# A change to a kernel

A Trainium2 kernel in raw Bass. Each change is traced through the code before it is run; then its result is given, and at the end why.

## The inputs

From the reference program:

~~~python
D_MODEL = 1024
BATCH = 1
SEQ = 256
DEPTH = 1
N_MEM = 256
HEAD_DIM = 64
FOX_HEADS = D_MODEL // HEAD_DIM
FOX_W = FOX_HEADS * HEAD_DIM
SB_HEADS = D_MODEL // HEAD_DIM
SB_W = SB_HEADS * HEAD_DIM
LRU_W = D_MODEL
LRU_BLOCKS = D_MODEL // HEAD_DIM
LRU_BW = LRU_W // LRU_BLOCKS
LRU_CONV = 4
LRU_C = 8.0
MEM_HEADS = 4
MEM_HD = D_MODEL // MEM_HEADS
MEM_W = MEM_HEADS * MEM_HD
N_BRANCH = 4
BRANCH_W = D_MODEL
D_FF = ((8 * D_MODEL // 3 + 255) // 256) * 256
FFN_CONV = 3
Q_BLOCK = 128
EPS = 1e-6
N_IN = 3 * FOX_W + FOX_HEADS + 2 * LRU_W + 3 * SB_W + MEM_W + N_BRANCH * D_MODEL
DEPTH_2 = 2
GRID_W = 64
CTX_LEN = 256
N_HEADS = 8
N_KV_HEADS = 2
HEAD_DIM_2 = 128
Q_PER_KV = N_HEADS // N_KV_HEADS
ROPE_THETA = 10000.0
GLA_HEADS = 4
GLA_DK = D_MODEL // 2 // GLA_HEADS
GLA_DV = D_MODEL // GLA_HEADS
GLA_RANK = 16
GLA_TAU = 16.0
GLA_CHUNK = 64
CONV_CH = D_MODEL
CONV_WIDTH = 31
D_FF_2 = -(-8 * D_MODEL // (3 * 256)) * 256
ALPHA = (2.0 * DEPTH_2) ** 0.25
def setup_inputs(seed=0):
    out = dict(first_inputs(seed))
    for name, value in second_inputs(seed + 1).items():
        if name != "x":
            out[name + "_2"] = value
    return out
def setup_inputs(seed=0):
    import zlib
    import numpy as np
    out = dict(_drawn_inputs(seed))
    spreads = {}
    factors = {'attn_norm_g': 6.676,
     'mem_norm_g': 8.0,
     'fox_q_norm_g': 8.0,
     'fox_k_norm_g': 8.0,
     'lru_conv_b': 5.65,
     'lru_b_a': 8.0,
     'lru_b_x': 8.0,
     'mem_q_norm_g': 8.0,
     'mem_k_norm_g': 8.0,
     'b_gate': 8.0,
     'ffn_norm_g': 4.93,
     'ffn_conv_b': 8.0,
     'ctx_2': 8.0,
     'c_ctx_2': 8.0,
     'b_ada_2': 6.706,
     'q_norm_2': 8.0,
     'k_norm_2': 8.0,
     'w_att_o_2': 7.4,
     'gla_w_a2_2': 8.0,
     'gla_b_a_2': 8.0,
     'gla_norm_2': 8.0,
     'conv_b_dw_2': 8.0,
     'conv_ln_g_2': 8.0,
     'conv_ln_b_2': 8.0}
    for name, (base, spread) in spreads.items():
        noise = np.random.default_rng([zlib.crc32(name.encode()), seed]).standard_normal(out[name].shape)
        drawn = base * np.exp(spread * noise) if base else spread * noise
        out[name] = jnp.asarray(drawn.astype(out[name].dtype))
    for name, factor in factors.items():
        out[name] = (out[name] * factor).astype(out[name].dtype)
    return out
~~~

## The kernel

This version passes the check below. Parts that the changes do not touch are left out, as marked.

~~~python
from contextlib import ExitStack
import numpy as np
import concourse.bass as bass
from concourse import mybir
F32 = mybir.dt.float32
BF16 = mybir.dt.bfloat16
U32 = mybir.dt.uint32
ALU = mybir.AluOpType
ACT = mybir.ActivationFunctionType
AX = mybir.AxisListType.X
P = 128
D = 1024
KC = D // P
S = 256
T2 = 2 * S
CTX = slice(0, S)
XS = slice(S, T2)
D_FF = 2816
FT = D_FF // P
LAYERS = 2
EPS = 1e-6
ALPHA = (2.0 * LAYERS) ** 0.25
NEG = -2.0 ** 100
SLOTS = 8
# ... lines 25 to 30 left out
ACT_SET_SIGMOID = 2
# ... lines 32 to 39 stand in the diff
    return 0 if kind == "ln_mixer" else first_column(layer)
# ... lines 41 to 60 left out
    at, out = 0, {}
# ... lines 62 to 82 left out
class Tally:
    def __init__(self, nc, ctx, counted):
        self.nc, self.ctx, self.counted = nc, ctx, counted
        self.primed = set(counted.get("primed", {}))
        self.sems, self.seen = {}, {}
    def sem(self, name):
        if name not in self.sems:
# ... lines 90 to 97 stand in the diff
        self.attends = not kind.endswith("_first")
        self.projects = not kind.endswith("_last")
        self.now = plan[number - 1][2] if kind.endswith("_last") else turn
        self.next = 0 if kind.endswith("_first") else turn + 1
    def start(self, name):
        counts = self.tally.counted.get(name, {})
        base = int(name in self.tally.primed) + sum(self.plan[p][2] * n for p, n in counts.items() if p < self.number)
        return self.turn * counts.get(self.number, 0) + base
    def unit(self, name):
        return 16 if name.startswith("loaded") else 1
    def done(self, name, k=0):
        return self.tally.sem(name), (self.start(name) + (k + 1)) * self.unit(name)
    def before(self, name, k=0):
        if self.number == min(self.tally.counted.get(name, {self.number: 0})):
            self.tally.seen.setdefault("primed", {})[name] = 1
        return self.tally.sem(name), (self.start(name) + k) * self.unit(name)
    def earlier(self, name, k):
        counts = self.tally.counted.get(name, {})
        n = int(name in self.tally.primed) + sum(self.plan[p][2] * n for p, n in counts.items() if p < self.number)
        return self.tally.sem(name), max(1, n - k)
    def so_far(self, name):
# ... lines 119 to 126 stand in the diff
    with ExitStack() as ctx:
        tally = Tally(nc, ctx, counted)
        def sb(name, *shape):
            return ctx.enter_context(nc.sbuf_tensor(name, [P, *shape], F32))
        X = sb("X", KC, T2)
        H = sb("H", KC, T2)
        YG = sb("YG", 3 * KC * T2)
        MX = sb("MX", KC, T2)
        SQ = sb("SQ", KC, T2)
        WORK = sb("WORK", 6144)
        PR = sb("PR", N_PARAMS)
        CN = sb("CN", N_CONSTS)
# ... lines 139 to 146 stand in the diff
        Y1 = [YG[:, n * KC * S:(n + 1) * KC * S].rearrange("p (c t) -> p c t", c=KC) for n in range(4)]
        Y2 = [YG[:, n * KC * T2:(n + 1) * KC * T2].rearrange("p (c t) -> p c t", c=KC) for n in range(3)]
        G = YG[:, 0:FT * T2].rearrange("p (c t) -> p c t", c=FT)
        SQF = SQ[:, :, :].rearrange("p c t -> p (c t)")
        MXF = MX[:, :, :].rearrange("p c t -> p (c t)")
# ... lines 152 to 155 left out
        def work(at, *shape):
            n = int(np.prod(shape))
            v = WORK[:, at:at + n]
            if len(shape) == 2:
                v = v.rearrange("p (a b) -> p a b", a=shape[0])
            return v
# ... lines 162 to 180 left out
        block = ctx.enter_context(nc.Block())
        def run(engine, bodies, prologue=None, ahead=(), heads=None):
            for number, (kind, layer, turns, _) in enumerate(plan):
                if number and (kind, layer) not in ahead:
                    engine.wait_ge(tally.sem("phase_done"), WORKERS * number)
                if kind == "lru_in":
                    engine.wait_ge(tally.sem("late_inputs"), 48)
                if kind == "stick":
                    engine.wait_ge(tally.sem("strict_cast"), 1)
                if prologue is not None:
# ... lines 191 to 199 stand in the diff
                            body(Step(tally, plan, number, turn))
                engine.drain().then_inc(tally.sem("phase_done"), 1)
        def soft_max(dve, s, k, logits, segments):
            dve.wait_ge(*s.done("logits", k))
# ... lines 204 to 291 left out
        dist = work(3072, 2, T2)
        eq, ek = work(4096, T2), work(4608, T2)
# ... lines 294 to 308 left out
        conv_sg = work(1024, T2)
# ... lines 310 to 318 stand in the diff
        att_ks = [SQF[:, 1024:1536], work(2048, T2)]
# ... lines 320 to 328 left out
        up_s = work(0, 2, T2)
        up_c = work(1024, 2, T2)
# ... lines 331 to 335 left out
        EVEN, ODD = slice(0, KC, 2), slice(1, KC, 2)
        t_sum = [MXF[:, i * KC * P:(i + 1) * KC * P].rearrange("p (c t) -> p c t", c=KC // 2) for i in range(4)]
# ... lines 338 to 343 stand in the diff
            sp.dma_start(PR[:, lam], params[:, lam]).then_inc(tally.sem("lam_loaded"), 16)
            for h in range(2):
                sp.dma_start(X[:, 4 * h:4 * h + 4, XS], x_in[:, 4 * h:4 * h + 4, :]).then_inc(tally.sem(f"x_loaded{h}"), 16)
# ... lines 347 to 357 left out
                        sp.wait_ge(tally.sem("unit"), last_use[slot])
# ... lines 359 to 371 left out
                            sp.wait_ge(tally.sem("unit"), turn * n + (first - n + u + 1))
# ... lines 373 to 381 left out
        def _(pe):
# ... lines 383 to 419 left out
                m.then_inc(tally.sem("mem_variance"), 1)
# ... lines 421 to 429 stand in the diff
                    pe.wait_ge(*s.before(f"taken_out{k}"))
# ... lines 431 to 568 left out
            def up(s):
                cols = slice(S if s.plan[s.number][0] == "up1" else first_column(s.layer), T2)
                for j in range(2):
                    pe.wait_ge(*s.before(f"hidden{j}"))
                    for u in range(2):
                        if j == 0 and u == 0:
                            pe.wait_ge(*s.done("loaded0"))
                            for c in range(KC):
# ... lines 577 to 589 stand in the diff
                acc = [bank[3 * j][:, 0:n] for j in range(2)]
                top = [bank[3 * j + 1][:, 0:n] for j in range(2)]
                cross = [bank[3 * j + 2][:, 0:n] for j in range(2)]
                def product(out, w, b, first=False):
                    for c in range(KC // 2):
                        m = pe.matmul(out, w[:, c, :], b[:, c, :], start=first and c == 0, stop=c == KC // 2 - 1,
                                      skip_group_check=not first)
# ... lines 597 to 603 stand in the diff
                            normalised(s, c, c0)
# ... lines 605 to 608 left out
                pe.wait_ge(tally.sem("t_summed"), 4 * s.layer + 4)
# ... lines 610 to 631 left out
            def down(s):
                c0 = S if s.plan[s.number][0] == "down1" else first_column(s.layer)
                cols = slice(0, S) if s.plan[s.number][0] == "down1" else slice(c0, T2)
                for j in range(2):
                    pe.wait_ge(*s.before(f"added{j}"))
                    for q in range(3):
# ... lines 638 to 643 stand in the diff
                pe.wait_ge(*s.earlier("affine", (KC - 1 - c) * (2 if c0 == 0 else 1)))
            def layernorm(s):
                c0 = norm_column(s.plan[s.number][0], s.layer)
                kind = s.plan[s.number][0]
# ... lines 648 to 740 left out
            def gla(s):
# ... lines 742 to 746 left out
                for d in range(2):
                    m = pe.matmul(bank[4 + d][:, :], W[0][0:48, d, :], glr[0:48, :], start=True, stop=True)
# ... lines 749 to 755 stand in the diff
                        pe.wait_ge(*s.before("v_taken"))
# ... lines 757 to 816 left out
                for e in range(2):
                    pe.wait_ge(*s.done("r_taken", e))
                    es = slice(e * P, (e + 1) * P)
                    for c in active:
# ... lines 821 to 825 left out
                        if c != orderb[0]:
# ... lines 827 to 833 stand in the diff
                cols = slice(first_column(s.layer), T2)
# ... lines 835 to 843 left out
            run(pe, {"prepare": prepare, "fox": fox, "lru_in": lru_in,
                     "stick": stick,
                     "memory": memory, "merge1": merge1, "out1": out_tiles, "norm_ffn1": norm_ffn1, "up1": up,
# ... lines 847 to 853 stand in the diff
        def _(act):
# ... lines 855 to 860 left out
            def rsqrt(s, out_ap, mean_ap, tmp, factor=1.0, name="rstd", eps=EPS):
                act.activation(tmp, mean_ap, ACT.Ln, bias=eps).then_inc(*s.tick("act"))
                fence(s)
                act.activation(out_ap, tmp, ACT.Exp, scale=-0.5, bias=float(np.log(factor)))\
                   .then_inc(*s.tick(name))
# ... lines 866 to 877 left out
            def square_mem(c):
                act.wait_ge(tally.sem("mem_loaded"), 16)
                act.activation(SQ[:, c, CTX], MX[:, c, CTX], ACT.Square).then_inc(tally.sem("mem_squared"), 1)
            def mem_rstd():
                act.wait_ge(tally.sem("mem_variance"), 1)
                act.activation(tile_sum[:, CTX], bank[3][:, 0:S], ACT.Ln, bias=EPS).then_inc(tally.sem("mem_rstd"), 1)
# ... lines 884 to 890 stand in the diff
                act.activation(e, y, ACT.Abs).then_inc(*s.tick("act"))
# ... lines 892 to 898 stand in the diff
                    act.wait_ge(*s.before("variance"))
                act.activation(sq2[:, j, 0:width], bank[j][:, 0:width], ACT.Square).then_inc(*s.tick("qk_squared"))
# ... lines 901 to 1006 left out
            def norm_ffn1(s):
                for c in range(KC):
                    act.activation(SQ[:, c, XS], X[:, c, XS], ACT.Square).then_inc(*s.tick("squared"))
                act.wait_ge(*s.done("variance"))
                rsqrt(s, work(0, S), bank[0][:, 0:S], work(512, S))
            def up1(s):
# ... lines 1013 to 1019 stand in the diff
                    act.wait_ge(*s.before(f"{freed}{j}"))
                    act.activation(held[j][:, i, 0:n], bank[3 * j][:, 0:n], ACT.Copy).then_inc(*s.tick(f"{made}_held{j}"))
                def gate(j, half, made):
                    act.wait_ge(*s.done(f"{made}{j}"))
# ... lines 1024 to 1030 left out
                for j in range(2):
# ... lines 1032 to 1037 stand in the diff
            def layernorm(s, dest, scale, shift):
# ... lines 1039 to 1101 left out
            def gla(s):
# ... lines 1103 to 1156 left out
                for u in range(2):
                    act.wait_ge(*s.done("unit", 5 + u))
# ... lines 1159 to 1167 stand in the diff
                act.wait_ge(*s.before("glu"))
                act.activation(conv_sg[:, 0:n], bank[1][:, 0:n], ACT.Sigmoid).then_inc(*s.tick("glu_sig"))
                for b in range(2):
                    act.wait_ge(*s.done("unit", 2 + 2 * b))
                    act.wait_ge(*s.before(f"mixed{b}"))
                    act.activation(sg2[:, b, 0:n], bank[2 + 2 * b][:, 0:n], ACT.Sigmoid).then_inc(*s.tick(f"gate{b}"))
            bodies = {"prepare": prepare, "fox": fox, "lru_in": lru_in,
# ... lines 1175 to 1181 stand in the diff
                    "conv": ACT_SET_SIGMOID, "conv_norm": ACT_SET_LN_EXP, "post_mixer": ACT_SET_LN_EXP,
# ... lines 1183 to 1185 left out
        def _(dve):
            def link(s, instruction):
                instruction.then_inc(*s.tick("dve"))
                dve.wait_ge(*s.so_far("dve"))
            def prepare(s):
# ... lines 1191 to 1214 left out
# ... lines 1215 to 1221 stand in the diff
                for c in range(KC):
# ... lines 1223 to 1225 left out
                dve.wait_ge(tally.sem("mem_normed"), 1)
# ... lines 1227 to 1233 stand in the diff
                for k, rows in enumerate((slice(64, FW), slice(0, FW - 64))):
# ... lines 1235 to 1349 left out
                    o.then_inc(*s.tick("q_taken"))
# ... lines 1351 to 1369 stand in the diff
                    dve.wait_ge(*s.done("unit", 2 * n + 1))
                    dve.wait_ge(*s.done(f"gate{n}"))
# ... lines 1372 to 1375 left out
                    else:
                        link(s, dve.tensor_tensor(sg[:, n, 0:w], sg[:, n, 0:w], bank[2 * n + 1][:, 0:w], ALU.mult))
# ... lines 1378 to 1385 stand in the diff
                c0 = first_column(s.layer)
# ... lines 1387 to 1393 left out
            def out1(s):
                for u in range(4):
# ... lines 1396 to 1416 stand in the diff
                    o = dve.tensor_scalar(up_s[:, 0, part * S:(part + 1) * S], b[:, part * S - c0:(part + 1) * S - c0],
# ... lines 1418 to 1430 left out
            def down2(s):
# ... lines 1432 to 1442 stand in the diff
                    g = bank[2 * j]
# ... lines 1444 to 1451 left out
                    dve.wait_ge(*s.done(f"gate_sig{j}"))
                    link(s, dve.tensor_tensor(c[:, 0:S], c[:, 0:S], up_s[:, j, 0:S], ALU.mult))
# ... lines 1454 to 1462 stand in the diff
                t = [v[:, :, 0:n] for v in t_sum]
                b11, b12, b21, b22 = (H[:, rows, cols] for rows in (EVEN, ODD) for cols in (left, right))
                made = tally.sem("t_summed")
                dve.tensor_tensor(t[0], b11, b12, ALU.subtract).then_inc(made, 1)
                dve.wait_ge(made, 4 * layer + 1)
                dve.scalar_tensor_tensor(t[1], t[0], -1.0, b22, ALU.mult, ALU.subtract).then_inc(made, 1)
                dve.tensor_tensor(t[2], b22, b12, ALU.subtract).then_inc(made, 1)
# ... lines 1470 to 1475 stand in the diff
                def sum_weights(j):
                    a, b = W[j], W[2 + j]
                    made = f"w_summed{j}"
                    dve.wait_ge(*s.done(f"loaded{j}"))
# ... lines 1480 to 1491 left out
                def corner(j):
                    dve.wait_ge(*s.done("unit", j))
                    dve.wait_ge(*s.done(f"v3_held{j}"))
                    add(held[j][:, 3, 0:n], held[j][:, 2, 0:n], bank[3 * j + 2][:, 0:n]).then_inc(*s.tick(f"corner_taken{j}"))
                def gated(j, half):
                    c = up_c[:, j, half * n:(half + 1) * n]
# ... lines 1498 to 1508 stand in the diff
                def right_hidden(j):
                    c = gated(j, 1)
                    dve.wait_ge(*s.done(f"corner_taken{j}"))
                    dve.scalar_tensor_tensor(G[:, s.turn * 2 + j, c0 + n:T2], c, -1.0, held[j][:, 3, 0:n], ALU.mult, ALU.mult)\
                       .then_inc(*s.tick(f"hidden{j}"))
                for j in range(2):
                    sum_weights(j)
# ... lines 1516 to 1531 stand in the diff
                link(s, o)
            def layernorm(s):
# ... lines 1534 to 1591 left out
            def gla(s):
# ... lines 1593 to 1675 left out
                silu(0)
# ... lines 1677 to 1683 stand in the diff
                link(s, o)
# ... lines 1685 to 1723 left out
            run(dve, {"prepare": prepare, "fox": fox, "lru_in": lru_in,
                      "stick": stick, "memory": memory, "merge1": merge1, "out1": out1, "norm_ffn1": norm_ffn1,
# ... lines 1726 to 1732 stand in the diff
            for name in sorted(tally.primed):
                pool.nop().then_inc(tally.sem(name), 1)
            number = {kind: n for n, (kind, layer, _, _) in reversed(list(enumerate(plan)))}
# ... lines 1736 to 1746 stand in the diff
def unit(w, col, width=P):
    rows = w.shape[0]
    out = np.zeros((P, KC, P), np.float32)
    out[:, 0:rows // P, :] = w[:, col:col + P].reshape(rows // P, P, P).transpose(1, 0, 2)
    return out.reshape(P, KC * P)
def weight_stream(a):
# ... lines 1753 to 1778 left out
    for l in range(LAYERS):
# ... lines 1780 to 1782 left out
        glu, gate = r + 1024, r + 1024 + 2048
# ... lines 1784 to 1796 left out
        out += [unit(w, gate + 2 * D + i * P) for i in range(8)]
# ... lines 1798 to 1804 stand in the diff
# ... lines 1805 to 1812 left out
    for at in (0, 32, 64, 96):
# ... lines 1814 to 1838 left out
    def put(name, block, at=0):
        block = np.asarray(block, np.float32)
# ... lines 1841 to 1863 left out
    half = P // 2
# ... lines 1865 to 1868 left out
    cols = np.arange(T2)
# ... lines 1870 to 1872 left out
    rows = np.arange(P)[:, None] % 64
# ... lines 1874 to 1880 left out
def kernel(**inputs):
# ... lines 1882 to 1889 left out
    def build(counted):
        nc = bacc.Bacc("TRN2", target_bir_lowering=False, num_devices=1)
        ins = {k: nc.dram_tensor(k, v.shape, F32, kind="ExternalInput").ap() for k, v in arrays.items()}
        out = nc.dram_tensor("out", (P, KC, S), F32, kind="ExternalOutput").ap()
        return nc, program(nc, out=out, counted=counted, **ins)
    _, counted = build({})
    _, counted = build(counted)
    nc, _ = build(counted)
# ... lines 1898 to 1900 left out
~~~

## The check

Each version is built for the chip and then run in the instruction-level simulator with its race detector on. The run must end, and the outputs must be finite and agree with the reference within bounds. A version can fail by a data race, a semaphore race, a deadlock, NaN or inf, wrong values, a read of memory that it has not written, or a refusal by the build. The simulator fills memory that was never written with NaN and refuses most reads of bytes that still belong to an earlier tile.

## Change 1, to the kernel above

~~~diff
--- before.py
+++ after.py
@@ -32,8 +32,17 @@
 ACT_SET_LN_EXP = 6
 WORKERS = 3
 ADA_TILES = 48
-ADA_SLOTS = 2
-ADA_MERGE, ADA_UP, ADA_DOWN = 6, 2, 6
+ADA_SLOTS = 6
+ADA_TURNS = {"merge1": (8, 0, 6), "out1": (2, 0, 3), "up1": (11, 0, 2), "before_down1": (1, 2, 4), "down1": (4, 0, 4)}
+def ada_plan():
+    first, loads, kept, out, slots = 0, [0] * ADA_SLOTS, 0, {}, []
+    for name, (turns, slot, count) in ADA_TURNS.items():
+        out[name] = (first, list(loads), kept, slot, count)
+        slots += list(range(slot, slot + count)) * turns
+        loads = [n + (turns if slot <= u < slot + count else 0) for u, n in enumerate(loads)]
+        first, kept = first + turns * count, kept + turns
+    return out, slots, kept
+ADA_AT, ADA_SLOT_OF, ADA_KEPT = ada_plan()
 def first_column(layer):
     return 0 if layer < LAYERS - 1 else S
 def norm_column(kind, layer):
@@ -90,8 +99,9 @@
             self.sems[name] = self.ctx.enter_context(self.nc.semaphore(name))
         return self.sems[name]
 class Step:
-    def __init__(self, tally, plan, number, turn):
+    def __init__(self, tally, plan, number, turn, counting=True):
         self.tally, self.plan, self.number, self.turn = tally, plan, number, turn
+        self.counting = counting
         self.made = {}
         self.layer = plan[number][1]
         kind = plan[number][0]
@@ -119,8 +129,9 @@
         return self.tally.sem(name), self.start(name) + self.made.get(name, 0)
     def tick(self, name):
         self.made[name] = self.made.get(name, 0) + 1
-        row = self.tally.seen.setdefault(name, {})
-        row[self.number] = row.get(self.number, 0) + 1
+        if self.counting:
+            row = self.tally.seen.setdefault(name, {})
+            row[self.number] = row.get(self.number, 0) + 1
         return self.tally.sem(name), self.unit(name)
 def program(nc, params, consts, stream, ada, cond, x_in, mem_in, ctx_in, out, counted):
     plan = phases()
@@ -139,8 +150,9 @@
         slots = sb("W", SLOTS, KC, P)
         W = [slots[:, u] for u in range(SLOTS)]
         small = sb("small", 64)
-        MODS = [sb(f"MOD{l}", ADA_TILES, 2) for l in range(LAYERS)]
-        ada_sums = sb("ada_sums", ADA_MERGE, 2)
+        MOD = sb("MOD", LAYERS * ADA_TILES, 2)
+        MODS = [MOD[:, l * ADA_TILES:(l + 1) * ADA_TILES, :] for l in range(LAYERS)]
+        ada_sums = sb("ada_sums", ADA_SLOTS, 2)
         tile_sum = sb("tile_sum", T2)
         lru_c = sb("lru_c", KC)
         bank = [ctx.enter_context(nc.psum_tensor(f"bank{b}", [P, 512], F32)) for b in range(8)]
@@ -191,9 +203,15 @@
                     prologue(kind)
                 if heads is not None and kind in heads:
                     heads[kind](layer)
-                body = bodies.get(kind.removesuffix("_first").removesuffix("_last"))
+                body = bodies.get((kind, layer), bodies.get(kind.removesuffix("_first").removesuffix("_last")))
                 if body is not None:
-                    if turns == 1:
+                    if isinstance(body, tuple):
+                        begin, middle, end = body
+                        begin(Step(tally, plan, number, 0, counting=False))
+                        with engine.Fori(0, turns - 1) as turn:
+                            middle(Step(tally, plan, number, turn), Step(tally, plan, number, turn + 1))
+                        end(Step(tally, plan, number, turns - 1, counting=False))
+                    elif turns == 1:
                         body(Step(tally, plan, number, 0))
                     else:
                         with engine.Fori(0, turns) as turn:
@@ -310,9 +328,10 @@
         sg2 = work(1536, 2, T2)
         sg_conv = work(1024, KC, T2)
         cond_rows = [MX[:, 4 * j:4 * j + 4, CTX] for j in range(2)]
-        cond_sig = work(2048, KC, S)
+        cond_sig = SQ[:, :, XS]
         ada_junk = work(2048, 4, S)
-        ada_w = [work(4096 + u * 1024, 4, S) for u in range(ADA_SLOTS)]
+        ada_w = [work(4096, 4, S), work(5120, 4, S), SQ[:, 0:4, CTX], SQ[:, 4:8, CTX], work(3072, 4, S),
+                 YG[:, FT * T2:FT * T2 + D].rearrange("p (c t) -> p c t", c=4)]
         mem_v = SQF[:, 0:512].rearrange("p (t e) -> p t e", t=2)
         att_n = SQF[:, 0:512]
         att_t = SQF[:, 512:768]
@@ -338,6 +357,17 @@
         w_sum = [[SQF[:, (4 * j + i) * 512:(4 * j + i + 1) * 512].rearrange("p (c m) -> p c m", c=KC // 2)
                   for i in range(4)] for j in range(2)]
         held = [work(2048 + j * 1024, 4, S) for j in range(2)]
+        HF, WF, half = H[:, :, :].rearrange("p c t -> p (c t)"), slots[:, :, :, :].rearrange("p u c m -> p (u c m)"), FT // 2 * S
+        g_sum = [v.rearrange("p (c t) -> p c t", c=FT // 2)
+                 for v in (HF[:, 0:half], MXF[:, 0:half], SQF[:, 0:half], WORK[:, 1024:1024 + half])]
+        tails = [HF[:, half:], MXF[:, half:], SQF[:, half:], WF[:, 6 * D:8 * D]]
+        places = [[(3, 0), (3, 512), (0, 512)], [(3, 1024), (3, 1536), (0, 896)],
+                  [(0, 0), (1, 0), (1, 512)], [(2, 0), (2, 512), (1, 896)]]
+        d_sum = [[tails[r][:, at:at + (3 if q == 2 else 4) * P].rearrange("p (c m) -> p c m", m=P)
+                  for q, (r, at) in enumerate(row)] for row in places]
+        down_held = work(1024 + half, 3, S)
+        down_u = work(1024 + half + 3 * S, 3, S)
+        down_gate = sb("down_gate", KC, 2)
         @block.sync
         def _(sp):
             lam = slice(PCOL["lru_lam"], PCOL["lru_lam"] + KC)
@@ -421,9 +451,9 @@
             def forget(s):
                 wf = PR[:, PCOL["wf"]:PCOL["wf"] + KC * FW].rearrange("p (c m) -> p c m", c=KC)
                 for c in range(KC):
-                    pe.wait_ge(*s.done("attn_normed", c))
+                    pe.wait_ge(*s.done("chunk_normed", c))
                     m = pe.matmul(bank[7][0:FW, 0:S], wf[:, c, :], H[:, c, XS], start=c == 0, stop=c == KC - 1)
-                m.then_inc(*s.tick("forget_logits"))
+                m.then_inc(*s.tick("logits"))
             def pv_pair(s, values, weights):
                 o = [bank[7][64 * k:64 * k + 64, 0:S] for k in range(2)]
                 for k in range(2):
@@ -577,13 +607,16 @@
                                 if s.plan[s.number][0] == "up2":
                                     normalised(s, c, cols.start)
                                 else:
-                                    pe.wait_ge(*s.earlier("ffn_normed", KC - 1 - c))
+                                    pe.wait_ge(*s.earlier("chunk_normed", KC - 1 - c))
                                 m = pe.matmul(bank[0][:, 0:T2 - cols.start], W[0][:, c, :], H[:, c, cols],
                                               start=c == 0, stop=c == KC - 1)
                             m.then_inc(*s.tick("unit"))
                         else:
                             project(s, 2 * j + u, bank[2 * j + u][:, 0:T2 - cols.start], cols)
             def up2(s):
+                if s.layer:
+                    up(s)
+                    return
                 c0 = first_column(s.layer)
                 left, right = split(c0)
                 n = (T2 - c0) // 2
@@ -597,7 +630,7 @@
                     return m
                 for j in range(2):
                     pe.wait_ge(*s.before(f"first_taken{j}"))
-                    pe.wait_ge(*s.before(f"left_hidden{j}"))
+                    pe.wait_ge(*s.before(f"acc_taken{j}"))
                     pe.wait_ge(*s.done(f"loaded{j}"))
                     for c in range(KC):
                         if j == 0:
@@ -638,6 +671,48 @@
                         u = 3 * j + q
                         project(s, u, bank[j][:, 0:T2 - c0], cols, src=G[:, 8 * q:min(8 * q + 8, FT), :],
                                 k=min(8, FT - 8 * q), first=q == 0, last=q == 2)
+            def down_strassen(s):
+                acc, top, cross = (bank[b][:, 0:S] for b in range(3))
+                def product(out, w, b, parts=(0, 1, 2), first=False, resumed=True):
+                    ends = {}
+                    for q in parts:
+                        n = 3 if q == 2 else 4
+                        for c in range(n):
+                            ends[q] = pe.matmul(out, w[q][:, c, :], b[:, 4 * q + c, :], start=first and q == 0 and c == 0,
+                                          stop=q == 2 and c == n - 1, skip_group_check=resumed and not first)
+                    return ends
+                def chunks(u, rows):
+                    return [W[u + q][:, rows, :] for q in range(3)]
+                def hidden(rows, cols):
+                    return G[:, slice(rows.start, FT, 2), cols]
+                pe.wait_ge(*s.before("acc_taken0"))
+                for u in range(3):
+                    pe.wait_ge(*s.done(f"loaded{u}"))
+                product(acc, chunks(0, EVEN), hidden(EVEN, CTX), first=True)[2].then_inc(*s.tick("p10"))
+                pe.wait_ge(*s.before("first_taken0"))
+                product(top, chunks(0, ODD), hidden(ODD, CTX), first=True)[2].then_inc(*s.tick("p20"))
+                pe.wait_ge(tally.sem("t_summed"), 7)
+                pe.wait_ge(*s.done("p1_held0"))
+                pe.wait_ge(*s.done("w_summed0", 1))
+                product(acc, d_sum[1], g_sum[1])[2].then_inc(*s.tick("v20"))
+                pe.wait_ge(*s.before("cross_taken0"))
+                pe.wait_ge(*s.done("w_summed0", 3))
+                ends = product(cross, d_sum[0], g_sum[0], (0, 1), first=True)
+                for q in range(2):
+                    ends[q].then_inc(*s.tick("unit"))
+                pe.wait_ge(tally.sem("t_summed"), 8)
+                pe.wait_ge(*s.done("v2_held0"))
+                product(acc, d_sum[2], g_sum[2])[2].then_inc(*s.tick("v30"))
+                product(cross, d_sum[0], g_sum[0], (2,), resumed=False)[2].then_inc(*s.tick("unit"))
+                pe.wait_ge(tally.sem("t_summed"), 9)
+                pe.wait_ge(*s.done("v3_held0"))
+                for u in range(3):
+                    pe.wait_ge(*s.done(f"loaded{3 + u}"))
+                ends = product(acc, chunks(3, ODD), g_sum[3])
+                for q in range(3):
+                    ends[q].then_inc(*s.tick("unit"))
+                pe.wait_ge(*s.done("corner_taken0"))
+                product(cross, d_sum[3], hidden(ODD, XS))[2].then_inc(*s.tick("c120"))
             def norm_ffn1(s):
                 mean_square(s, bank[0][:, 0:S], XS, "variance")
             def normalised(s, c, c0):
@@ -749,7 +824,7 @@
                 m.then_inc(*s.tick("unit"))
                 pe.wait_ge(*s.before("scored"))
                 project(s, 1, bank[1][:, :], slice(0, T2))
-                pe.wait_ge(*s.before("gla_rstd"))
+                pe.wait_ge(*s.before("head_rstd"))
                 project(s, 2, bank[0][:, 0:n], slice(c0, T2))
                 def value_half(t, half):
                     if t == 0 and half == 0:
@@ -827,7 +902,7 @@
                             m = pe.matmul(o, states[:, 1, c, es], qdecay[:, 1, cs], start=False, stop=True)
                 m.then_inc(*s.tick("gla_out"))
                 for e in range(2):
-                    pe.wait_ge(*s.done("gla_squared", e))
+                    pe.wait_ge(*s.done("head_squared", e))
                     m = pe.matmul(bank[0][:, 0:n], const("mean256"), dist[:, e, 0:n], start=e == 0, stop=e == 1)
                 m.then_inc(*s.tick("variance"))
             def conv(s):
@@ -847,7 +922,7 @@
                      "down1": down, "ln_mixer": layernorm, "attend": attend,
                      "gla": gla, "conv": conv, "conv_norm": layernorm, "merge2": merge2,
                      "out2": out_tiles,
-                     "post_mixer": layernorm, "ln_ffn": layernorm, "up2": up2, "down2": down, "post_ffn": layernorm},
+                     "post_mixer": layernorm, "ln_ffn": layernorm, "up2": up2, "down2": down, "post_ffn": layernorm, ("down2", 0): down_strassen},
                 ahead=[("fox_first", 0), ("up1", 0), ("attend_first", 0), ("attend_first", 1), ("up2", 0), ("up2", 1)]
                 + follows)
         @block.scalar
@@ -884,7 +959,7 @@
                 act.wait_ge(tally.sem("mem_rstd"), 1)
                 act.activation(tile_sum[:, CTX], tile_sum[:, CTX], ACT.Exp, scale=-0.5).then_inc(tally.sem("mem_rstd"), 1)
             def forget(s):
-                act.wait_ge(*s.done("forget_logits"))
+                act.wait_ge(*s.done("logits"))
                 y, e = small_f[0:FW, 0, :], small_f[0:FW, 1, :]
                 act.activation(y, bank[7][0:FW, 0:S], ACT.Identity, bias=par("bf", 0, FW)).then_inc(*s.tick("act"))
                 fence(s)
@@ -892,7 +967,7 @@
                 fence(s)
                 act.activation(e, e, ACT.Exp, scale=-1.0).then_inc(*s.tick("act"))
                 fence(s)
-                act.activation(e, e, ACT.Ln, bias=1.0).then_inc(*s.tick("forget_ln"))
+                act.activation(e, e, ACT.Ln, bias=1.0).then_inc(*s.tick("log1p"))
             def square_pair(s, j, unit_event, width):
                 act.wait_ge(*s.done("unit", unit_event))
                 if j == 0:
@@ -1013,7 +1088,16 @@
                 for j in range(2):
                     act.wait_ge(*s.done(f"gate_conv{j}"))
                     act.activation(up_s[:, j, 0:S], up_c[:, j, 0:S], ACT.Sigmoid).then_inc(*s.tick(f"gate_sig{j}"))
+            def up2_plain(s):
+                n = T2 - first_column(s.layer)
+                for j in range(2):
+                    act.wait_ge(*s.done("unit", 2 * j))
+                    act.wait_ge(*s.before(f"hidden{j}"))
+                    act.activation(up_s[:, j, 0:n], bank[2 * j][:, 0:n], ACT.Sigmoid).then_inc(*s.tick(f"gate_sig{j}"))
             def up2(s):
+                if s.layer:
+                    up2_plain(s)
+                    return
                 n = (T2 - first_column(s.layer)) // 2
                 def hold(j, i, made, freed):
                     act.wait_ge(*s.done(f"{made}{j}"))
@@ -1032,6 +1116,13 @@
                     hold(j, 2, "v3", "corner_taken")
                 for j in range(2):
                     gate(j, 1, "cross_taken")
+            def down_strassen(s):
+                x = X[:, bass.ds(s.turn * 2, 2), :]
+                act.activation(x, x, ACT.Copy, scale=ALPHA).then_inc(*s.tick("x_scaled"))
+                for i, (made, freed, b) in enumerate((("p10", "first_taken0", 0), ("v20", "cross_taken0", 0), ("v30", "corner_taken0", 0))):
+                    act.wait_ge(*s.done(made))
+                    act.wait_ge(*s.before(freed))
+                    act.activation(down_held[:, i, :], bank[b][:, 0:S], ACT.Copy).then_inc(*s.tick(f"{made[:-1]}_held0"))
             def condition(layer):
                 act.wait_ge(tally.sem("cond_loaded"), 16)
                 act.activation(cond_sig, MX[:, :, CTX], ACT.Sigmoid).then_inc(tally.sem("cond_sig"), 1)
@@ -1159,9 +1250,9 @@
                     act.activation(gr[:, u, 0:n], bank[6 + u][:, 0:n], ACT.Exp, scale=-1.0).then_inc(*s.tick("r_exp"))
                 act.wait_ge(*s.done("gla_out"))
                 for e in range(2):
-                    act.activation(dist[:, e, 0:n], bank[6 + e][:, 0:n], ACT.Square).then_inc(*s.tick("gla_squared"))
+                    act.activation(dist[:, e, 0:n], bank[6 + e][:, 0:n], ACT.Square).then_inc(*s.tick("head_squared"))
                 act.wait_ge(*s.done("variance"))
-                rsqrt(s, eq[:, 0:n], bank[0][:, 0:n], ek[:, 0:n], 1.0, "gla_rstd")
+                rsqrt(s, eq[:, 0:n], bank[0][:, 0:n], ek[:, 0:n], 1.0, "head_rstd")
             def conv(s):
                 n = T2 - first_column(s.layer)
                 act.wait_ge(*s.done("unit", 1))
@@ -1175,7 +1266,7 @@
                       "stick": stick, "memory": memory, "merge1": merge1, "norm_ffn1": norm_ffn1, "up1": up1,
                       "ln_mixer": ln_mixer, "attend": attend, "gla": gla,
                       "conv": conv, "conv_norm": conv_norm, "post_mixer": post_mixer, "ln_ffn": ln_ffn,
-                      "up2": up2, "post_ffn": post_ffn}
+                      "up2": up2, "post_ffn": post_ffn, ("down2", 0): down_strassen}
             sets = {"prepare": ACT_SET_LN_EXP, "lru_in": ACT_SET_SIGMOID, "stick_first": ACT_SET_LN_EXP,
                     "merge1": ACT_SET_SIGMOID,
                     "norm_ffn1": ACT_SET_LN_EXP, "up1": ACT_SET_SIGMOID, "ln_mixer": ACT_SET_LN_EXP,
@@ -1215,7 +1306,7 @@
                 dve.wait_ge(*s.done("rstd"))
                 for c in range(KC):
                     dve.scalar_tensor_tensor(H[:, c, XS], X[:, c, XS], par("attn_g", c), work(1024, S), ALU.mult, ALU.mult)\
-                       .then_inc(*s.tick("attn_normed"))
+                       .then_inc(*s.tick("chunk_normed"))
                 forget(s)
             def norm_mem(layer):
                 dve.wait_ge(tally.sem("mem_rstd"), 2)
@@ -1227,7 +1318,7 @@
                 dve.memset(tile_sum[:, :], 0.0)
             def forget(s):
                 y, e = small_f[0:FW, 0, :], small_f[0:FW, 1, :]
-                dve.wait_ge(*s.done("forget_ln"))
+                dve.wait_ge(*s.done("log1p"))
                 link(s, dve.scalar_tensor_tensor(e, y, 0.0, e, ALU.min, ALU.subtract))
                 link(s, dve.memset(y, 1.0))
                 link(s, dve.tensor_tensor_scan(forget_f[0:FW, :], y, e, 0.0, ALU.mult, ALU.add))
@@ -1351,19 +1442,21 @@
             def condition(layer):
                 dve.wait_ge(tally.sem("cond_sig"), 1)
                 dve.tensor_tensor(MX[:, :, CTX], MX[:, :, CTX], cond_sig, ALU.mult).then_inc(tally.sem("ada_done"), 1)
-            def ada_tile(n, k):
-                u = k % ADA_SLOTS
-                dve.wait_ge(tally.sem("ada_done"), n + (k + 1))
-                dve.wait_ge(tally.sem(f"ada_loaded{u}"), (n + (k - u)) * 8 + 16)
+            def ada_tile(name, turn, k):
+                first, loads, _, slot, count = ADA_AT[name]
+                u = slot + k
+                dve.wait_ge(tally.sem("ada_done"), turn * count + (first + k + 1))
+                dve.wait_ge(tally.sem(f"ada_loaded{u}"), turn * 16 + (loads[u] + 1) * 16)
                 dve.scalar_tensor_tensor(ada_junk, ada_w[u], 1.0, cond_rows[0], ALU.mult, ALU.mult,
                                          accum_out=ada_sums[:, k, 0:1])
                 dve.scalar_tensor_tensor(ada_w[u], ada_w[u], 1.0, cond_rows[1], ALU.mult, ALU.mult,
                                          accum_out=ada_sums[:, k, 1:2]).then_inc(tally.sem("ada_done"), 1)
-            def ada_keep(n, layer, tile, count, kept):
-                dve.wait_ge(tally.sem("ada_done"), n + (count + 1))
-                dve.tensor_copy(MODS[layer][:, bass.ds(tile, count), :], ada_sums[:, 0:count, :])\
+            def ada_keep(name, turn):
+                first, _, kept, _, count = ADA_AT[name]
+                dve.wait_ge(tally.sem("ada_done"), turn * count + (first + count + 1))
+                dve.tensor_copy(MOD[:, bass.ds(turn * count + first, count), :], ada_sums[:, 0:count, :])\
                    .then_inc(tally.sem("ada_kept"), 1)
-                dve.wait_ge(tally.sem("ada_kept"), kept)
+                dve.wait_ge(tally.sem("ada_kept"), turn + (kept + 1))
             def merge(s, count, cols):
                 w = T2 - cols.start
                 for n in range(count):
@@ -1378,8 +1471,8 @@
                         dve.tensor_tensor(dest, dest, sg[:, n, 0:w], ALU.add).then_inc(*s.tick(f"mixed{n}"))
                     dve.wait_ge(*s.done(f"mixed{n}"))
                     for k in ((0, 1), (2,), (3, 4), (5,))[n]:
-                        ada_tile(s.turn * ADA_MERGE, k)
-                ada_keep(s.turn * ADA_MERGE, 0, s.turn * ADA_MERGE, ADA_MERGE, s.turn + 1)
+                        ada_tile("merge1", s.turn, k)
+                ada_keep("merge1", s.turn)
             def merge1(s):
                 merge(s, 4, XS)
             def merge2(s):
@@ -1396,21 +1489,21 @@
                     dve.wait_ge(*s.done("unit", u))
                     t = X[:, s.turn * 4 + u, XS]
                     dve.tensor_tensor(t, t, bank[u][:, 0:S], ALU.add).then_inc(*s.tick(f"added{u}"))
+                    if u < 3:
+                        ada_tile("out1", s.turn, u)
+                ada_keep("out1", s.turn)
             def ada_before_down1(layer):
-                n = ADA_TILES + ADA_UP * 11
-                for k in range(2):
-                    ada_tile(n, k)
-                ada_keep(n, 1, n - ADA_TILES, 2, 8 + 11 + 1)
+                for k in range(4):
+                    ada_tile("before_down1", 0, k)
+                ada_keep("before_down1", 0)
             def down1(s):
-                n = s.turn * ADA_DOWN + (ADA_TILES + ADA_UP * 11 + 2)
                 for j in range(2):
                     dve.wait_ge(*s.done("unit", 3 * j + 2))
                     t = X[:, s.turn * 2 + j, XS]
                     dve.tensor_tensor(t, t, bank[j][:, 0:S], ALU.add).then_inc(*s.tick(f"added{j}"))
-                    for k in range(3 * j, 3 * j + 3):
-                        ada_tile(n, k)
-                ada_keep(n, 1, s.turn * ADA_DOWN + (ADA_UP * 11 + 2), ADA_DOWN,
-                         s.turn + (8 + 11 + 1 + 1))
+                    for k in range(2 * j, 2 * j + 2):
+                        ada_tile("down1", s.turn, k)
+                ada_keep("down1", s.turn)
             def gated_add(s, u, tile, b, gate):
                 c0 = first_column(s.layer)
                 for part in ([0, 1] if c0 == 0 else [1]):
@@ -1432,11 +1525,83 @@
                 for j in range(2):
                     dve.wait_ge(*s.done("unit", 3 * j + 2))
                     gated_add(s, j, s.turn * 2 + j, bank[j], 40)
+            def sum_down(s, i):
+                n = s.turn
+                a, b = [W[q] for q in range(3)], [W[3 + q] for q in range(3)]
+                if i == 0:
+                    for u in range(6):
+                        dve.wait_ge(*s.done(f"loaded{u}"))
+                    dve.wait_ge(*s.before("c120"))
+                for q in range(3):
+                    even, odd = slice(0, 6 if q == 2 else 8, 2), slice(1, 6 if q == 2 else 8, 2)
+                    one, two = ((b[q][:, even, :], b[q][:, odd, :]), (d_sum[0][q], a[q][:, even, :]),
+                                (a[q][:, even, :], b[q][:, even, :]), (d_sum[1][q], a[q][:, odd, :]))[i]
+                    o = dve.tensor_tensor(d_sum[i][q], one, two, ALU.add)
+                o.then_inc(*s.tick("w_summed0"))
+                if i != 2:
+                    dve.wait_ge(*s.done("w_summed0", i))
+            def sum_g(i):
+                b11, b12, b21, b22 = (G[:, slice(first, FT, 2), cols] for first in range(2) for cols in (CTX, XS))
+                made = tally.sem("t_summed")
+                if i == 0:
+                    dve.tensor_tensor(g_sum[0], b11, b12, ALU.subtract).then_inc(made, 1)
+                elif i == 1:
+                    dve.wait_ge(made, 6)
+                    dve.scalar_tensor_tensor(g_sum[1], g_sum[0], -1.0, b22, ALU.mult, ALU.subtract).then_inc(made, 1)
+                elif i == 2:
+                    dve.tensor_tensor(g_sum[2], b22, b12, ALU.subtract).then_inc(made, 1)
+                else:
+                    dve.wait_ge(made, 7)
+                    dve.scalar_tensor_tensor(g_sum[3], g_sum[1], -1.0, b21, ALU.mult, ALU.subtract).then_inc(made, 1)
+            def down_begin(s):
+                dve.tensor_scalar(down_gate[:, :, :], MODS[0][:, 40:48, :], -1.0, None, ALU.mult)                   .then_inc(tally.sem("t_summed"), 1)
+                for i in (0, 1):
+                    sum_g(i)
+                for i in (0, 1):
+                    sum_down(s, i)
+                sum_g(2)
+                for i in (2, 3):
+                    sum_down(s, i)
+                sum_g(3)
+            def down_parts(s):
+                tile = s.turn * 2
+                def add(u, part, block, sign):
+                    gate = (MODS[0][:, bass.ds(tile + u + 40, 1), 1 - part:2 - part] if sign > 0 else
+                            down_gate[:, bass.ds(tile + u, 1), 1 - part:2 - part]).rearrange("p a b -> p (a b)")
+                    x = X[:, tile + u, part * S:(part + 1) * S]
+                    return dve.scalar_tensor_tensor(x, block, gate, x, ALU.mult, ALU.add)
+                def join(i, held, b, made):
+                    dve.tensor_tensor(down_u[:, i, :], down_held[:, held, :], bank[b][:, 0:S], ALU.add)\
+                       .then_inc(*s.tick(made))
+                    dve.wait_ge(*s.done(made))
+                def total(u):
+                    link(s, dve.tensor_tensor(tile_sum[:, :], tile_sum[:, :], X[:, tile + u, :], ALU.add))
+                dve.wait_ge(*s.done("p1_held0"))
+                dve.wait_ge(*s.done("p20"))
+                join(0, 0, 1, "first_taken0")
+                dve.wait_ge(*s.done("x_scaled"))
+                link(s, add(0, 0, down_u[:, 0, :], 1))
+                dve.wait_ge(*s.done("v3_held0"))
+                dve.wait_ge(*s.done("unit", 2))
+                join(1, 2, 2, "corner_taken0")
+                link(s, add(1, 1, down_u[:, 1, :], -1))
+                dve.wait_ge(*s.done("unit", 5))
+                add(1, 0, bank[0][:, 0:S], -1).then_inc(*s.tick("acc_taken0"))
+                dve.wait_ge(*s.done("acc_taken0"))
+                total(1)
+                dve.wait_ge(*s.done("c120"))
+                join(2, 1, 2, "cross_taken0")
+                link(s, add(0, 1, down_u[:, 2, :], 1))
+                total(0)
+            def down_middle(s, following):
+                down_parts(s)
+                for i in range(4):
+                    sum_down(following, i)
             def norm_ffn1(s):
                 dve.wait_ge(*s.done("rstd"))
                 for c in range(KC):
                     dve.scalar_tensor_tensor(H[:, c, XS], X[:, c, XS], par("ffn_g", c), work(0, S), ALU.mult, ALU.mult)\
-                       .then_inc(*s.tick("ffn_normed"))
+                       .then_inc(*s.tick("chunk_normed"))
             def up1(s):
                 for j in range(2):
                     f = s.turn * 2 + j
@@ -1454,9 +1619,21 @@
                     dve.wait_ge(*s.done("unit", 2 * j + 1))
                     dve.tensor_tensor(G[:, f, 0:S], c[:, 0:S], bank[2 * j + 1][:, 0:S], ALU.mult)\
                        .then_inc(*s.tick(f"hidden{j}"))
-                    ada_tile(s.turn * ADA_UP + ADA_TILES, j)
-                ada_keep(s.turn * ADA_UP + ADA_TILES, 1, s.turn * ADA_UP, ADA_UP, s.turn + (8 + 1))
+                    ada_tile("up1", s.turn, j)
+                ada_keep("up1", s.turn)
+            def up2_plain(s):
+                c0 = first_column(s.layer)
+                n = T2 - c0
+                for j in range(2):
+                    f = s.turn * 2 + j
+                    dve.wait_ge(*s.done(f"gate_sig{j}"))
+                    link(s, dve.tensor_tensor(up_c[:, j, 0:n], up_s[:, j, 0:n], bank[2 * j][:, 0:n], ALU.mult))
+                    dve.wait_ge(*s.done("unit", 2 * j + 1))
+                    dve.tensor_tensor(G[:, f, c0:T2], up_c[:, j, 0:n], bank[2 * j + 1][:, 0:n], ALU.mult)\
+                       .then_inc(*s.tick(f"hidden{j}"))
             def sum_hidden(layer):
+                if layer:
+                    return
                 c0 = first_column(layer)
                 left, right = split(c0)
                 n = (T2 - c0) // 2
@@ -1470,6 +1647,9 @@
                 dve.wait_ge(made, 4 * layer + 2)
                 dve.scalar_tensor_tensor(t[3], t[1], -1.0, b21, ALU.mult, ALU.subtract).then_inc(made, 1)
             def up2(s):
+                if s.layer:
+                    up2_plain(s)
+                    return
                 c0 = first_column(s.layer)
                 n = (T2 - c0) // 2
                 add = lambda o, a, b: dve.tensor_tensor(o, a, b, ALU.add)
@@ -1498,11 +1678,11 @@
                     dve.wait_ge(*s.done(f"gate_sig{j}", half))
                     link(s, dve.tensor_tensor(c, c, up_s[:, j, half * n:(half + 1) * n], ALU.mult))
                     return c
-                def left_hidden(j):
+                def acc_taken(j):
                     c = gated(j, 0)
                     dve.wait_ge(*s.done("unit", 2 + j))
                     dve.scalar_tensor_tensor(G[:, s.turn * 2 + j, c0:c0 + n], c, -1.0, bank[3 * j][:, 0:n], ALU.mult, ALU.mult)\
-                       .then_inc(*s.tick(f"left_hidden{j}"))
+                       .then_inc(*s.tick(f"acc_taken{j}"))
                 def cross(j):
                     dve.wait_ge(*s.done(f"c12{j}"))
                     add(up_c[:, j, n:2 * n], held[j][:, 1, 0:n], bank[3 * j + 2][:, 0:n]).then_inc(*s.tick(f"cross_taken{j}"))
@@ -1516,16 +1696,16 @@
                     first(j)
                 for j in range(2):
                     corner(j)
-                left_hidden(0)
+                acc_taken(0)
                 cross(0)
-                left_hidden(1)
+                acc_taken(1)
                 cross(1)
                 for j in range(2):
                     right_hidden(j)
             def modulation(s):
                 mod = MODS[s.layer]
                 b = PR[:, PCOL[f"b_ada{s.layer}"]:PCOL[f"b_ada{s.layer}"] + 48].rearrange("p (c o) -> p c o", o=1)
-                dve.wait_ge(tally.sem("ada_kept"), 8 + 11 + 1 + 4)
+                dve.wait_ge(tally.sem("ada_kept"), ADA_KEPT)
                 link(s, dve.tensor_tensor(mod[:, :, :], mod[:, :, :], wide(b, 2), ALU.add))
                 for at in (8, 32):
                     o = dve.tensor_scalar(mod[:, at:at + 8, :], mod[:, at:at + 8, :], 1.0, None, ALU.add)
@@ -1677,7 +1857,7 @@
                 state(1)
                 state(2)
                 silu(1)
-                dve.wait_ge(*s.done("gla_rstd"))
+                dve.wait_ge(*s.done("head_rstd"))
                 for e in range(2):
                     o = dve.scalar_tensor_tensor(dist[:, e, 0:n], bank[6 + e][:, 0:n], par(f"gla_g{s.layer}", e),
                                                  eq[:, 0:n], ALU.mult, ALU.mult)
@@ -1726,7 +1906,7 @@
                       "up1": up1, "down1": down1, "ln_mixer": layernorm,
                       "attend": attend, "gla": gla, "conv": conv, "conv_norm": layernorm, "merge2": merge2,
                       "out2": out2, "post_mixer": layernorm, "ln_ffn": layernorm, "up2": up2, "down2": down2,
-                      "post_ffn": layernorm},
+                      "post_ffn": layernorm, ("down2", 0): (down_begin, down_middle, down_parts)},
                 heads={"lru_in": norm_mem, "stick_first": cast_strict, "merge1": condition, "down1": ada_before_down1, "up2": sum_hidden})
         @block.gpsimd
         def _(pool):
@@ -1736,11 +1916,13 @@
             pool.wait_ge(tally.sem("phase_done"), WORKERS * number["memory_first"])
             pool.dma_start(MX[:, :, CTX], cond).then_inc(tally.sem("cond_loaded"), 16)
             pool.wait_ge(tally.sem("phase_done"), WORKERS * number["merge1"])
-            for n in range(LAYERS * ADA_TILES):
-                if n >= ADA_SLOTS:
-                    pool.wait_ge(tally.sem("ada_done"), n - ADA_SLOTS + 2)
-                pool.dma_start(ada_w[n % ADA_SLOTS], ada[n].rearrange("p (c t) -> p c t", c=4))\
-                    .then_inc(tally.sem(f"ada_loaded{n % ADA_SLOTS}"), 16)
+            last = {}
+            for n, u in enumerate(ADA_SLOT_OF):
+                if u in last:
+                    pool.wait_ge(tally.sem("ada_done"), last[u] + 2)
+                pool.dma_start(ada_w[u], ada[n].rearrange("p (c t) -> p c t", c=4))\
+                    .then_inc(tally.sem(f"ada_loaded{u}"), 16)
+                last[u] = n
     return tally.seen
 def columns(v):
     return np.asarray(v).reshape(-1, P).T
@@ -1798,7 +1980,8 @@
         out += [unit(a["w_conv_o_2"][l], i * P) for i in range(8)]
         out += [unit(a["w_out_2"][l], i * P) for i in range(8)]
         for f in range(0, FT, 2):
-            out += [unit(a[name][l], (f + j) * P) for name in ("w_ff_gate_2", "w_ff_up_2") for j in range(2)]
+            tiles = [("w_ff_gate_2", f), ("w_ff_up_2", f), ("w_ff_gate_2", f + 1), ("w_ff_up_2", f + 1)]
+            out += [unit(a[name][l], i * P) for name, i in (tiles if l else tiles[0::2] + tiles[1::2])]
         for i in range(8):
             out += [unit(a["w_ff_down_2"][l][q_ * D:(q_ + 1) * D], i * P) for q_ in range(3)]
     return np.stack(out)
~~~

### Trace

**1. Inventory.**
- Constants: `ADA_SLOTS` goes from 2 to 6. `ada_plan` assigns 96 tiles over the five entries of `ADA_TURNS`.
- `Step` gains `counting`, and `tick` skips its row when it is off.
- `MOD` replaces two tensors, and `ada_sums` uses `ADA_SLOTS` rows.
- `run` accepts (begin, middle, end) and keys of (kind, layer).
- `cond_sig` moves to SQ's XS half. `ada_w` gains places in SQ CTX, WORK 3072 and the tail of YG.
- New views are `g_sum`, `d_sum`, `down_held` and `down_u`; `down_gate` is a new tensor.
- Semaphores are renamed: logits, log1p, chunk_normed, head_rstd, head_squared, acc_taken.
- Layer 1's `up2` becomes plain, and the stream order for l=1 changes.
- Layer 0's `down2` becomes a seven-product form on banks 0, 1 and 2.
- Pool's load loop follows `ADA_SLOT_OF`.

**2. Do the ada counts close?** 8·6 + 2·3 + 11·2 + 4 + 4·4 = 96 tiles, and 8+2+11+1+4 = 26 kept. The first values are 0, 48, 54, 76 and 80. `ada_done` starts at 1 from `condition`. out1 turn 1, k=2 waits for 3+48+2+1 = 54, which is 1 plus the 53 earlier tiles. Slot 2 has had 8 loads before out1, so turn 1 waits 16+144 = 160, its tenth load. before_down1 on slot 2 waits 11·16 = 176. down1 turn 3 keeps columns 92..95. All agree.

**3. Can a load overwrite a slot in use?** Pool waits `last[u] + 2`. For n=6 this is 2, meaning the condition and tile 0 are done. For n=76, last[2]=53 gives 55. For n=80, last[0]=74 gives 76. The DVE's in-place write precedes each count. One DMA per slot is in flight, so each full 16 is unambiguous.

**4. Are the new ada bytes free?** YG's tail is 11264..12288, which is exactly its end; G stops at 11264 and Y1 at 8192. Slot 4 is WORK 3072..4096, formerly the second half of `cond_sig` in the same phase. Junk is 2048..3072. SQ CTX is disjoint from `cond_sig` and from norm_ffn1's `SQ[:, c, XS]`. up1's `up_s` and `up_c` end at 2048. The offsets of `sg` and the out1 operands are left out.

**5. Do the merged semaphore names miscount?** `start` sums every earlier phase. `chunk_normed` gets 8 in prepare and 8 in norm_ffn1. up1's `earlier` with k=7..0 gives 9..16, matching its chunks. For `head_rstd`, `before` becomes a wait for all earlier ticks, or a primed one, and neither can hang. Other users of these names are left out.

**6. Does the split loop count rightly?** Layer 0 `down2` has four turns. Begin ticks `w_summed0` 4 times and three middles tick 12, giving 16, equal to 4 turns × the row of 4. `down_parts` runs in three middles and the end. `following` uses turn+1, so its waits are start+4(turn+1)+k+1. Begin and end are excluded from the row.

**7. Is the algebra right when every weight sum is `ALU.add`?** Let A1 be the first output tile, A2 the second, and B the even/odd rows of G by CTX/XS.
- g0 = B11−B12, g1 = B12−B11−B22, g2 = B22−B12, g3 = B22−B12+B11−B21.
- d0 = A21+A22, d1 = d0+A11, d2 = A11+A21, d3 = d1+A12.
- v3 = A11B11 + d1g1 + d2g2 = −A21B11 + A22B12 − A22B11 − A22B22.
- v3 + d0g0 = −(A21B12+A22B22), added with the negated gate.
- v3 + A22g3 = −(A21B11+A22B21), also negated.
- v2 + d0g0 + d3B22 = A11B12+A12B22.
- p1+p2 is the first corner.

All four destinations in `add` match: (0,0,+), (1,1,−), (1,0,−), (0,1,+).

**8. Do the layouts overlap?** half = 11·256 = 2816, leaving tails of 1280 in H, MX and SQ. H holds 0..512, 512..896, 896..1280. MX holds the same three ranges. SQ holds 0..1024. W slots 6 and 7 hold four blocks of 512. WORK: g3 is 1024..3840, held to 4608, `down_u` to 5376, under 6144.

**9. Can SP overwrite slots 6 and 7?** down2 uses slots 0..5. If the next phase's loads go in slot order, slot 5's load waits for unit 5 of the last turn. Only d0 and d1 lie in W, and PE reads both before unit 5. d3, read later for `c120`, is in SQ and MX. The SP lines are left out, so the order of slots is not shown, but nothing printed breaks it.

**10. Are slots 0..5 released too early?** Units 0..2 tick after the d0 products, which follow `done("w_summed0", 3)`; the DVE has then finished reading a and b. Units 3..5 tick on PE's last reads of b. DVE reads W only for sums, so the release is ordered.

**11. PSUM handshakes, turns 0, 1 and 3.**
- Bank 0: p10, then p1_held0, v20, v2_held0, v30, v3_held0, unit 5, and `acc_taken0` before the next p10.
- Bank 1: p20 is read under `first_taken0`, which gates the next turn.
- Bank 2: d0 ends at unit 2, `corner_taken0` precedes c12, and `cross_taken0` precedes the next start.

The Trainium skill's PSUM page says `first_mm` clears a whole bank's bits; each accumulator has its own bank, so the interleaved starts do not disturb each other. The split cross group starts once and stops in part 2. Each join takes one PSUM input.

**12. t_summed.** up2 layer 0 gives 4, `down_gate` 5, then g0..g3 give 6..9. `sum_g(1)` waits 6 and `sum_g(3)` waits 7. PE waits 7, 8 and 9. Layer 1's `sum_hidden` returns, so nothing later depends on 4·layer.

**13. Cycle between engines?** The DVE's sums for turn t+1 need loads released by units 0..5 of turn t, all issued before `c120`. PE's next v20 needs those sums. Begin needs nothing from this phase's PE. ACT's holds wait on the previous turn's joins. No cycle appears.

**14. DVE hazards.** Joins are waited, `add` results pass through `link` or `acc_taken0`, and `total` follows. The Trainium skill's VectorE page warns that a same-engine read-after-write needs a semaphore; each such pair has one. `x_scaled` precedes the first X add. d_sum is rewritten only after `done("c120")`.

**15. Plain up2, layer 1.** The stream gives gate f, up f, gate f+1, up f+1 in slots 0..3 and banks 0..3. DVE reads bank 2j and 2j+1. `before("hidden{j}")` protects the banks and `up_s`. The earlier Strassen used unnegated weights with sign −1, as step 7 derives, so the positive product here is right.

**16. What happens after down2 layer 0?** `added0` and `added1` no longer tick there. If a PE phase in `follows` used them as its wait for post_ffn, it would start early. Those waits and `gated_add`'s remaining lines are left out, as is the gate's column order 1−part. The printed lines show no such dependency.

**17. Weighing.** No certain fault was found. The riskiest new access is d_sum in W slots 6 and 7, closed by unit 5 following all reads of d0 and d1, given slot-ordered loads. The handover to post_ffn is the residual doubt, as a data race. The forecast is a pass.

Verdict before the run: it passes the check (chance of passing: 77 in 100).

### Result

The version passed the check. It also gave the right result on a Trainium2 chip.

## Why change 1 passed

A near version failed with a data race:

~~~text
RaceCondition: Single-core race (core 0)
READ(X) without proper synchronization with prior op WRITE(X) which is DVE instruction #2002, but this READ is only synchronized with DVE instructions through #2001.
[cut]
~~~

From that version to this one:

~~~diff
--- before.py
+++ after.py
@@ -692,5 +692,5 @@
                 pe.wait_ge(*s.before("first_taken0"))
                 product(top, chunks(0, ODD), hidden(ODD, CTX), first=True)[2].then_inc(*s.tick("p20"))
-                pe.wait_ge(tally.sem("t_summed"), 6)
+                pe.wait_ge(tally.sem("t_summed"), 7)
                 pe.wait_ge(*s.done("p1_held0"))
                 pe.wait_ge(*s.done("w_summed0", 1))
@@ -701,9 +701,9 @@
                 for q in range(2):
                     ends[q].then_inc(*s.tick("unit"))
-                pe.wait_ge(tally.sem("t_summed"), 7)
+                pe.wait_ge(tally.sem("t_summed"), 8)
                 pe.wait_ge(*s.done("v2_held0"))
                 product(acc, d_sum[2], g_sum[2])[2].then_inc(*s.tick("v30"))
                 product(cross, d_sum[0], g_sum[0], (2,), resumed=False)[2].then_inc(*s.tick("unit"))
-                pe.wait_ge(tally.sem("t_summed"), 8)
+                pe.wait_ge(tally.sem("t_summed"), 9)
                 pe.wait_ge(*s.done("v3_held0"))
                 for u in range(3):
@@ -1547,13 +1547,13 @@
                     dve.tensor_tensor(g_sum[0], b11, b12, ALU.subtract).then_inc(made, 1)
                 elif i == 1:
-                    dve.wait_ge(made, 5)
+                    dve.wait_ge(made, 6)
                     dve.scalar_tensor_tensor(g_sum[1], g_sum[0], -1.0, b22, ALU.mult, ALU.subtract).then_inc(made, 1)
                 elif i == 2:
                     dve.tensor_tensor(g_sum[2], b22, b12, ALU.subtract).then_inc(made, 1)
                 else:
-                    dve.wait_ge(made, 6)
+                    dve.wait_ge(made, 7)
                     dve.scalar_tensor_tensor(g_sum[3], g_sum[1], -1.0, b21, ALU.mult, ALU.subtract).then_inc(made, 1)
             def down_begin(s):
-                link(s, dve.tensor_scalar(down_gate[:, :, :], MODS[0][:, 40:48, :], -1.0, None, ALU.mult))
+                dve.tensor_scalar(down_gate[:, :, :], MODS[0][:, 40:48, :], -1.0, None, ALU.mult)                   .then_inc(tally.sem("t_summed"), 1)
                 for i in (0, 1):
                     sum_g(i)
~~~

The easiest place to break was `down_begin`, which runs on a `Step` with `counting=False`. There `tick` raises the semaphore but adds nothing to `tally.seen`. For `w_summed0` this balances: 4 ticks in begin and 4 in each of three middles make 16, which is four turns times the counted row of 4. A `dve` tick in begin would have no such partner, because the three counted middles and the uncounted end already supply four turns of five.

The passing code keeps `dve` out of begin: `down_gate` is written with `.then_inc(tally.sem("t_summed"), 1)`, on a semaphore with fixed thresholds. Layer 0's `up2` leaves it at 4, `down_gate` makes 5, and g0 to g3 make 6 to 9. The waits 6 and 7 in `sum_g` and 7, 8 and 9 on PE match this, and the wait for 6 also covers `down_gate`.

The near version used `link(s, ...)` there. That left `dve` one above its count, so every later `dve.wait_ge(*s.so_far("dve"))` in the phase could pass one increment early. The message shows this: a READ(X) synchronized through #2001 when the write is #2002. The pair is likely an `add` into X and the `total` that reads it. The deciding rule, that the wait in `link` must reach the producer's own increment, comes from the code's counting and the message; the Trainium skill's VectorE page says the DRAIN does not replace such a wait.

The trace in hindsight. The forecast rests mainly on steps 6, 11, 12 and 14, and steps 2, 3, 7 and 8 recount correctly. Step 6 balances `w_summed0` at 16, and step 12 places `down_gate` at 5 with g0 to g3 at 6 to 9. Neither asks whether begin raises any semaphore that the counted middles and the end already balance, which is the risk that the near version met. Step 14 finds a wait for each pair but does not recount the `dve` total behind `so_far`. Steps 4, 5, 9 and 16 leaned on left-out lines. The pass settles in the simulator the doubts about slots 6 and 7 and about the handover to post_ffn.

To carry over. When a counted loop is split into begin, middle and end with begin and end uncounted, check for each semaphore raised through `tick` that begin plus the middles plus end raise it by exactly turns times the counted row, helper ticks such as `link` included.
